# A change to a kernel

A Trainium2 kernel in raw Bass. Each change is traced through the code before it is run; then its result is given, and at the end why.

## The inputs

From the reference program:

~~~python
D_MODEL = 1024
BATCH = 1
SEQ = 1024
DEPTH = 1
DEC_BATCH = 8
DEC_SEQ = 8
PAST_LEN = 8192
PAGE_SIZE = 128
EPS = 1e-6
CONV_W = 4
LRU_WIDTH = D_MODEL
LRU_BLOCKS = 16
LRU_BLOCK = LRU_WIDTH // LRU_BLOCKS
LRU_C = 8.0
GLA_HEADS = 4
GLA_DK = D_MODEL // (2 * GLA_HEADS)
GLA_DV = D_MODEL // GLA_HEADS
GLA_RANK = 16
GLA_TAU = 16.0
GLA_CHUNK = 64
SSD_HEADS = 16
SSD_HEADDIM = D_MODEL // SSD_HEADS
SSD_WIDTH = SSD_HEADS * SSD_HEADDIM
SSD_GROUPS = 2
SSD_STATE = 64
SSD_CHUNK = 64
SSD_CONV_CH = SSD_WIDTH + 2 * SSD_GROUPS * SSD_STATE
MEM_TOKENS = 256
XA_HEADS = 4
XA_HD = D_MODEL // XA_HEADS
D_FF = 256 * (-(-(8 * D_MODEL) // (3 * 256)))
N_BRANCH = 3
IN_SIZES = (LRU_WIDTH, LRU_WIDTH,
            GLA_HEADS * GLA_DK, GLA_HEADS * GLA_DK, GLA_HEADS * GLA_DV, GLA_HEADS * GLA_DV, GLA_RANK,
            SSD_WIDTH, SSD_CONV_CH, SSD_HEADS,
            N_BRANCH * D_MODEL)
N_IN = sum(IN_SIZES)
kernel_name = 'hybrid_lru_gla_ssd_decoder_step'
~~~

The reference program's inputs, by name, type and shape:

~~~text
x_prompt: float32 [1, 1024, 1024]
x_sample: float32 [8, 8, 1024]
mem_prompt: float32 [1, 256, 1024]
state_lru_h: float32 [1, 8, 1024]
state_lru_conv: float32 [1, 8, 3, 1024]
state_gla_S: float32 [1, 8, 4, 128, 256]
state_ssd_h: float32 [1, 8, 16, 64, 64]
state_ssd_conv: float32 [1, 8, 3, 1280]
cache_mem_k: float32 [1, 8, 256, 4, 256]
cache_mem_v: float32 [1, 8, 256, 4, 256]
norm_mix: float32 [1, 1024]
w_in: float32 [1, 1024, 10528]
lru_conv_w: float32 [1, 4, 1024]
lru_conv_b: float32 [1, 1024]
lru_wa: float32 [1, 16, 64, 64]
lru_ba: float32 [1, 1024]
lru_wx: float32 [1, 16, 64, 64]
lru_bx: float32 [1, 1024]
lru_lambda: float32 [1, 1024]
w_lru_out: float32 [1, 1024, 1024]
gla_w_alpha: float32 [1, 16, 512]
gla_b_alpha: float32 [1, 512]
gla_norm: float32 [1, 256]
w_gla_out: float32 [1, 1024, 1024]
ssd_conv_w: float32 [1, 4, 1280]
ssd_conv_b: float32 [1, 1280]
ssd_dt_bias: float32 [1, 16]
ssd_a_log: float32 [1, 16]
ssd_d: float32 [1, 16]
ssd_norm: float32 [1, 1024]
w_ssd_out: float32 [1, 1024, 1024]
w_mix_out: float32 [1, 1024, 1024]
norm_xattn: float32 [1, 1024]
norm_mem: float32 [1, 1024]
w_xq: float32 [1, 1024, 1024]
w_xk: float32 [1, 1024, 1024]
w_xv: float32 [1, 1024, 1024]
w_xo: float32 [1, 1024, 1024]
norm_ffn: float32 [1, 1024]
w_ffn_gate: float32 [1, 1024, 2816]
w_ffn_up: float32 [1, 1024, 2816]
w_ffn_down: float32 [1, 2816, 1024]
norm_final: float32 [1024]
~~~

## The kernel

This version passes the check below. Parts that the changes do not touch are left out, as marked.

~~~python
from contextlib import ExitStack
import concourse.bass as bass
from concourse import mybir
F32 = mybir.dt.float32
F32R = mybir.dt.float32r
ALU = mybir.AluOpType
ACT = mybir.ActivationFunctionType
AX_X = mybir.AxisListType.X
P = 128
D = 1024
DT = D // P
LP = 1024
# ... lines 13 to 15 left out
T = LP + TS
TT = LP // P
GROUPS = [(0, 384), (384, 384), (768, 320)]
# ... lines 19 to 24 left out
CT = SCC // P
# ... lines 26 to 31 stand in the diff
WT = 1152
SLOTS = 3
GELU_C = 0.7978845608028654
C_LX, C_LG, C_Q, C_K, C_V, C_R, C_LOW = 0, 1024, 2048, 2560, 3072, 4096, 5120
C_Z, C_XBC, C_DT, C_GATE = 5136, 6160, 7440, 7456
R_CONV, R_H0, R_CW, R_CB, R_BA, R_BX, R_LAM = 0, 24, 32, 36, 37, 38, 39
R_NMIX, R_NX, R_NFFN, R_NFIN, R_NMEM, R_NSSD, R_GLA, NROW = 40, 41, 42, 43, 44, 45, 46, 47
Q_CONV, Q_CW, Q_CB, QROW = 0, 24, 28, 29
def gap_parts(b, tiles, gaps):
    parts, steps = {}, 3 * DT
    todo = [(t, g) for t in tiles for g in range(len(GROUPS))]
    at = 0
    for gap, n in gaps:
        parts[gap] = []
        while n:
            m = min(n, steps - at)
            parts[gap].append((f"og{b}_{todo[0][0]}", *todo[0], at, at + m))
            at, n = at + m, n - m
            if at == steps:
                at = 0
# ... lines 52 to 71 left out
GAPS |= gap_parts(2, range(DT), [(("q", _q, _i), 12) for _q in range(2 * TT) for _i in range(2)]
# ... lines 73 to 78 stand in the diff
                jobs.append(f"{name}:{g}")
            if first == 0 and g == 0:
                w.append(("in", C_GATE + int(name[2]) * D + t * P, f"{name}:2"))
    def banks(name, n=len(GROUPS)):
        jobs.extend(f"{name}:{g}" for g in range(n))
    def use(tiles, *names, n=len(GROUPS)):
        for name in names:
            banks(name, n)
        if len(tiles) == 2 and len(w) % SLOTS == SLOTS - 1:
            tiles = tiles[::-1]
        w.extend((*tile, f"{names[-1]}:{n - 1}") for tile in tiles)
    for c in range(TT + 1):
        if c == 2:
            jobs.extend(["pk0", "pk1"])
        banks(f"xt{c}", 2)
    def out_jobs(b, name):
        for t in range(DT):
# ... lines 96 to 104 stand in the diff
    for t in range(DT):
        if t + 1 < DT:
            use([("in", C_LX + (t + 1) * P)], f"lx{t + 1}")
# ... lines 108 to 160 left out
    banks(f"sy{q + 1}", 1)
    for i in range(2):
        gap(("s", NB + i))
# ... lines 164 to 183 stand in the diff
        if c < PAIRS:
            banks(f"sk{2 * c}", 4)
# ... lines 186 to 207 left out
WLIST, JOBS = plan()
# ... lines 209 to 218 left out
FIRST_W = {}
for _n, _tile in enumerate(WLIST):
    FIRST_W.setdefault(_tile[:2], _n)
def build(nc, ins, outs):
    I, O = ins, outs
    ctx = ExitStack()
    with ctx:
        def sb(name, shape, dt=F32):
            return ctx.enter_context(nc.sbuf_tensor(name, shape, dt))
        def sem(name):
            return ctx.enter_context(nc.semaphore(name))
# ... lines 230 to 233 left out
        def at(name, shape, dt, offset):
            return nc.alloc_sbuf_tensor_at(name, shape, dt, offset=base + offset)
        HALF = 4 * DT * T
        Hh = at("Hh", [P, DT, T], F32R, 0)
        Hl = at("Hl", [P, DT, T], F32R, HALF)
        Yh = at("Yh", [P, DT, T], F32R, 2 * HALF)
# ... lines 240 to 249 stand in the diff
        Wh = at("Wh", [P, SLOTS, DT, P], F32R, 4 * HALF + 4 * SLOTS * DT * P)
        Wr = at("Wr", [P, SLOTS, DT, P], F32, 4 * HALF)
        Wl = at("Wl", [P, SLOTS, DT, P], F32R, 4 * HALF)
        WK = sb("WK", [P, 8 * WT])
        ident = sb("ident", [P, P])
        ones = sb("ones", [P, P])
# ... lines 256 to 264 left out
        PV = sb("PV", [P, DT, NROW])
# ... lines 266 to 271 left out
        NSC = sb("NSC", [P, DT])
        LAM = sb("LAM", [P, 4, DT])
        EPSC = sb("EPSC", [P, 1])
        ST = sb("ST", [P, 48])
        def wk(i, n=WT, off=0):
            return WK[:, i * WT + off:i * WT + off + n]
        PS = ctx.enter_context(nc.psum_tensor("PS", [P, RING, 512], F32))
        PM = ctx.enter_context(nc.psum_tensor("PM", [P, 2, 512], F32))
# ... lines 280 to 314 left out
        def XW(q):
            c, g = divmod(q, 2)
# ... lines 317 to 327 stand in the diff
        Ps = at("Ps", [P, 2 * M], F32, 4 * HALF + 8 * DT * M)
        PTs = at("PTs", [P, 4, P], F32, 4 * HALF + 8 * DT * M + 8 * M)
        Os = at("Os", [P, 2 * XD], F32, 4 * HALF + 8 * DT * M + 16 * M)
# ... lines 331 to 345 left out
            return LP + LS * b - first_token(b)
# ... lines 347 to 354 stand in the diff
            return wk(1)[:, 0:T] if t % 2 == 0 else YA[:, min(t + 2, DT - 1)]
# ... lines 356 to 369 left out
        w_loaded = [sem(f"w_loaded{i}") for i in range(SLOTS)]
        w_split = sem("w_split")
        w_hi = sem("w_hi")
# ... lines 373 to 377 left out
        stored = sem("stored")
# ... lines 379 to 382 left out
        def ready(eng, name):
            i, n = JOB[name]
            eng.wait_ge(ps_ready[i], n + 1)
        def read(eng, name):
            i, n = JOB[name]
            eng.wait_ge(ps_free[i], n + 1)
        def free_bank(eng, name):
            i, n = JOB[name]
            if n:
                eng.wait_ge(ps_free[i], n)
# ... lines 393 to 411 left out
        def bank(name):
            return PS[:, JOB[name][0]]
        def done(ins, name):
            ins.then_inc(ps_ready[JOB[name][0]], 1)
# ... lines 416 to 422 stand in the diff
                sems[name] = sem(name)
            return sems[name]
# ... lines 425 to 432 left out
        def _(sp):
# ... lines 434 to 471 left out
            for n, (kind, col, _) in enumerate(WLIST):
# ... lines 473 to 479 left out
                if kind == "fd":
# ... lines 481 to 483 left out
                    sp.dma_start(dst, tile.rearrange("(k p) m -> p k m", p=P)).then_inc(w_loaded[n % SLOTS], 16)
                elif kind == "lowdt":
                    for i, start in enumerate((C_LOW, C_DT)):
                        tile = I["w_in"][0, :, start:start + 64]
                        ins = sp.dma_start(Wr[:, n % SLOTS, :, 64 * i:64 * i + 64], tile.rearrange("(k p) m -> p k m", p=P))
                        ins.then_inc(w_loaded[n % SLOTS] if i else S("dt_in"), 16)
                else:
                    tile = I[src[kind]][0, :, col:col + P]
                    sp.dma_start(Wr[:, n % SLOTS], tile.rearrange("(k p) m -> p k m", p=P)).then_inc(w_loaded[n % SLOTS], 16)
        @block.gpsimd
        def _(pool):
            chain = [0]
            def link(ins):
                chain[0] += 1
                ins.then_inc(masks, 1)
                pool.wait_ge(masks, chain[0])
# ... lines 500 to 527 left out
            def split_to(end):
                for n in range(splits[0], min(end, NW)):
# ... lines 530 to 537 stand in the diff
                splits[0] = max(splits[0], end)
            split_to(FIRST_W["in", C_Z + 7 * P] + 1 + SLOTS)
            def weight_x(q, part=None):
# ... lines 541 to 554 left out
                elif part != "skip":
                    dst = pairs(wk(5)[0:TS, g * 512:(g + 1) * 512])
                    pool.tensor_tensor(dst, x, per_head(WJ(c)), ALU.mult).then_inc(S("wx2"), 1)
# ... lines 558 to 580 left out
        def _(pe):
# ... lines 582 to 591 left out
            def fill(gap):
                for name, t, g, first, end in GAPS[gap]:
                    w = FIRST_W["in", C_GATE + int(name[2]) * D + t * P]
                    t0, n = GROUPS[g]
                    if first == 0:
                        pe.wait_ge(w_split, w + 1)
                        free_bank(pe, f"{name}:{g}")
                    for s in range(first, end):
                        L, R = ((Wh, Hh), (Wh, Hl), (Wl, Hh))[s % 3]
# ... lines 601 to 604 left out
            def project(name, w, Rh, Rl):
                pe.wait_ge(w_split, w + 1)
                for g in range(len(GROUPS)):
                    project_group(name, w, g, Rh, Rl)
            def project_by_tile(names, w, by_tile, between={}):
                pe.wait_ge(w_split, w + 2)
                for name in names:
                    for g in range(len(GROUPS)):
                        free_bank(pe, f"{name}:{g}")
                for k in range(DT):
                    if k in between:
                        between[k]()
                    pe.wait_ge(S(by_tile[0]), by_tile[1] + k + 1)
                    for j, name in enumerate(names):
                        for i, (L, R) in enumerate(((Wh, Hh), (Wh, Hl), (Wl, Hh))):
                            for g, (t0, n) in enumerate(GROUPS):
                                mm = pe.matmul(bank(f"{name}:{g}")[:, 0:n], L[:, (w + j) % SLOTS, k, :],
                                               R[:, k, t0:t0 + n], start=(k == 0 and i == 0),
# ... lines 623 to 628 stand in the diff
                for c in range(TT + 1):
# ... lines 630 to 655 left out
            def out_jobs(b, kind):
                for t in range(DT):
                    if b == 0:
                        project(f"og{b}_{t}", FIRST_W["in", C_GATE + b * D + t * P], Hh, Hl)
# ... lines 660 to 668 stand in the diff
                for k in range(DT):
                    if k % 4 == 0:
                        free_bank(pe, f"{name}:{k // 4}")
                    mm = turn(bank(f"{name}:{k // 4}")[:, k % 4 * P:(k % 4 + 1) * P], MR[:, i, k * P:(k + 1) * P], P)
                    if k % 4 == 3:
                        done(mm, f"{name}:{k // 4}")
# ... lines 675 to 695 left out
            pe.wait_ge(w_split, 2)
# ... lines 697 to 985 left out
# ... lines 986 to 1006 stand in the diff
                    free_bank(pe, f"{name}:{m}")
                    for t in range(4):
                        mm = turn(bank(f"{name}:{m}")[:, t * P:(t + 1) * P], src[:, t, m * P:(m + 1) * P], P)
                    done(mm, f"{name}:{m}")
            for t in range(DT):
                name, w = f"mx{t}", FIRST_W["mix", t * P]
                pe.wait_ge(w_split, w + 1)
                if t == 0:
                    for g in range(3):
                        free_bank(pe, f"mx0:{g}")
                    for k in range(DT):
                        pe.wait_ge(S("mi_lo"), k + 1)
# ... lines 1019 to 1022 left out
                for g in range(3):
# ... lines 1024 to 1027 left out
                    for c in range(3 * g, 3 * g + 3):
                        n = P if c < TT else TS
# ... lines 1030 to 1053 stand in the diff
                    read(pe, f"xq{DT - 1}:2")
# ... lines 1055 to 1154 left out
            for a in range(2):
                read(pe, f"xv{TT - 1}:{a}")
# ... lines 1157 to 1175 stand in the diff
                if c:
                    e = c - 1
                    pe.wait_ge(S("f_lo"), 2 * c)
                    for t in range(DT):
                        name = f"fd{e}_{t}"
                        w = FIRST_W["fd", (e, t // 4)]
                        pe.wait_ge(w_split, w + 1)
                        for g, (t0, n) in enumerate(GROUPS):
                            free_bank(pe, f"{name}:{g}")
                            for k in range(2):
                                for i, (L, R) in enumerate(((Wh, Fh), (Wh, Fl), (Wl, Fh))):
                                    lhsT = L[:, w % SLOTS].rearrange("p (k a) m -> p k (a m)", k=2)[:, k, t % 4 * P:(t % 4 + 1) * P]
                                    mm = pe.matmul(bank(f"{name}:{g}")[:, 0:n], lhsT, R[:, e % 2, k, t0:t0 + n],
                                                   start=(k == 0 and i == 0), stop=(k == 1 and i == 2))
                            done(mm, f"{name}:{g}")
# ... lines 1191 to 1197 stand in the diff
                name = f"yt{c}"
# ... lines 1199 to 1207 left out
        def _(act):
            chain = [0]
            def link(ins):
                chain[0] += 1
                ins.then_inc(act_chain, 1)
                act.wait_ge(act_chain, chain[0])
# ... lines 1214 to 1222 left out
            def store(dst, src):
                n_stores[0] += 1
                act.dma_start(dst, src).then_inc(stored, 16)
# ... lines 1226 to 1237 left out
            def copy_gates(gap):
                for name, t, g, first, end in GAPS[gap]:
# ... lines 1240 to 1246 left out
                    if g == 2:
# ... lines 1248 to 1253 stand in the diff
                    act.dma_start(merged[b, t], wk(4 + t % 2)[:, 0:T]).then_inc(S(f"m_put{t % 2}"), 16)
# ... lines 1255 to 1258 left out
                    act.dma_start(wk(2 + t % 2)[:, 0:T], merged[b - 1, t]).then_inc(S(f"m_get{t % 2}"), 16)
# ... lines 1260 to 1265 stand in the diff
                        link(act.activation(KVh[:, DT - 1, 0:D], MR[:, i], ACT.Square, accum_out=ST[:, 30 + i:31 + i]))
                    act.activation(ST[:, 30:32], ST[:, 30:32], ACT.Sqrt, bias=EPSC[:], scale=1.0 / D)\
                        .then_inc(S("act_step"), 1)
                if b > 0:
                    branch_done(act, b)
                    if b == 2:
                        act.dma_start(MR, I["mem_prompt"][0].rearrange("(m p) f -> p m f", p=P)).then_inc(S("mem_in"), 16)
                    get_gate(0)
                    get_gate(1)
                    for t in range(DT):
                        act.wait_ge(S(f"m_get{t % 2}"), 32 * ((b - 1) * DT // 2 + t // 2 + 1))
# ... lines 1277 to 1288 stand in the diff
                    else:
                        branch_done(act, b)
                    all_groups(f"og{b}_{t}", wk(t % 2), ACT.Tanh, scale=0.5)
                    if t:
                        put(t - 1)
# ... lines 1294 to 1299 stand in the diff
                if c == 0:
# ... lines 1301 to 1308 left out
            def roots_x(c):
# ... lines 1310 to 1314 left out
                act.activation(ST[0:n, c:c + 1], ST[0:n, c:c + 1], ACT.Sqrt, bias=EPSC[0:n],
                               scale=1.0 / D).then_inc(S("x_std"), 1)
# ... lines 1317 to 1325 left out
            act.activation(LAM[:, 0], LAM[:, 0], ACT.Exp, scale=-1.0).then_inc(S("act_step"), 1)
# ... lines 1327 to 1346 left out
            for t in range(DT):
                act.activation(wk(6)[:, 0:T], GB(t), ACT.Square).then_inc(S("g_sq"), 1)
# ... lines 1349 to 1354 left out
                act.activation(wk(2)[:, 0:T], wk(2)[:, 0:T], ACT.Exp, bias=NSC[:, t:t + 1],
                               scale=NSC[:, t:t + 1]).then_inc(S("a"), 1)
                all_groups(f"li{t}", wk(4), ACT.Tanh, bias=SC[:, t, 2:3], scale=0.5)
                act.wait_ge(S("g_inner"), t + 1)
                act.activation(wk(6)[:, 0:T], wk(6)[:, 0:T], ACT.Tanh, scale=GELU_C).then_inc(S("g_tanh"), 1)
                act.wait_ge(S("u_var"), t + 1)
                act.activation(wk(3)[:, 0:T], wk(3)[:, 0:T], ACT.Sqrt, scale=0.25).then_inc(S("u_mult"), 1)
# ... lines 1362 to 1670 left out
            act.wait_ge(stored, 16 * n_stores[0])
# ... lines 1672 to 1686 left out
            act.activation(YI[1][0:TS], PM[0:TS, 1, :], ACT.Copy).then_inc(S("act_step"), 1)
# ... lines 1688 to 1700 left out
            def load_xt(t):
                cols = slice(t * P, (t + 1) * P)
                act.dma_start(XT[:, t % 2, 0:TT], I["x_prompt"][0, :, cols].rearrange("(c p) f -> p c f", p=P))\
# ... lines 1704 to 1778 stand in the diff
            def probs(c):
# ... lines 1780 to 1784 left out
                for h in range(XH):
                    ins = act.activation(Pr(c)[0:n, h * M:(h + 1) * M],
                                         bank(f"{name}:{h // 2}")[0:n, h % 2 * M:(h % 2 + 1) * M], ACT.Exp, bias=ST[0:n, 32 + 4 * (c % 2) + h:33 + 4 * (c % 2) + h],
                                         scale=XD ** -0.5,
# ... lines 1789 to 1863 left out
            for k in range(DT):
# ... lines 1865 to 1874 stand in the diff
                    name = f"fg{c}_{i}"
# ... lines 1876 to 1879 left out
                    act.activation(wk(q % 4)[:, 0:T], wk(4 + q % 2)[:, 0:T], ACT.Tanh, scale=0.5).then_inc(S("f_th"), 1)
                    act.wait_ge(S("f_h"), q + 1)
# ... lines 1882 to 1884 left out
            for t in range(DT):
# ... lines 1886 to 1892 stand in the diff
            act.wait_ge(S("nrm_rs"), 1)
            for c in range(TT + 1):
# ... lines 1895 to 1898 left out
                for a in range(2):
                    ready(act, f"{name}:{a}")
                    freed(act.activation(wk(c % 2)[0:n, 512 * a:512 * a + 512], bank(f"{name}:{a}")[0:n], ACT.Copy,
                                         scale=ST[0:n, c:c + 1]), f"{name}:{a}")
# ... lines 1903 to 1908 left out
            act.wait_ge(stored, 16 * n_stores[0])
        @block.vector
        def _(dve):
            chain = [0]
            def link(ins):
                chain[0] += 1
                ins.then_inc(dve_chain, 1)
                dve.wait_ge(dve_chain, chain[0])
            def stt(out, in0, scalar, in1, op0, op1):
                return dve.scalar_tensor_tensor(out=out, in0=in0, scalar=scalar, in1=in1, op0=op0, op1=op1)
            MUL, ADD, SUB = ALU.mult, ALU.add, ALU.subtract
            def lo_sum(t):
                dve.wait_ge(S("mi_hi"), t + 1)
                dve.tensor_tensor(Hl[:, t], wk(4 + t % 2)[:, 0:T], Hh[:, t].bitcast(F32), SUB).then_inc(S("mi_lo"), 1)
            def scale_memory():
                dve.wait_ge(S("act_step"), STEP["mem_std"])
                link(dve.reciprocal(ST[:, 30:32], ST[:, 30:32]))
                for i in range(2):
                    dve.tensor_scalar(MR[:, i], MR[:, i], ST[:, 30 + i:31 + i], None, MUL).then_inc(S("mem_scaled"), 1)
            def weigh_memory():
                ready(dve, "mt1:1")
                for i in range(2):
                    name = f"mt{i}"
                    for a in range(2):
                        ready(dve, f"{name}:{a}")
                        ins = dve.tensor_tensor(MRT[:, i, 4 * a:4 * a + 4],
                                                bank(f"{name}:{a}").rearrange("p (k m) -> p k m", k=4),
# ... lines 1936 to 1941 stand in the diff
# ... lines 1942 to 1954 left out
                    else:
                        dve.wait_ge(S(f"m_get{t % 2}"), 32 * ((b - 1) * DT // 2 + t // 2 + 1))
# ... lines 1957 to 1967 stand in the diff
                                 (seqs(dst), lambda k: xin_s[:, :, k:k + LS])):
                    link(dve.tensor_scalar(out, src(0), taps[0], bias, MUL, ADD))
# ... lines 1970 to 1974 left out
            dve.memset(EPSC[:], EPS).then_inc(S("dve_step"), 1)
# ... lines 1976 to 2035 left out
            for t in range(DT):
# ... lines 2037 to 2044 left out
                stt(TZ, U, 1.0, TZ, ADD, MUL).then_inc(S("u_var"), 1)
# ... lines 2046 to 2359 left out
            scale_y(q + 1)
# ... lines 2361 to 2385 stand in the diff
            for k in range(1, DT):
# ... lines 2387 to 2400 stand in the diff
                if c >= 2:
                    read(dve, f"xs{c - 2}:1")
                mx = ST[0:n, 32 + 4 * (c % 2):36 + 4 * (c % 2)]
# ... lines 2404 to 2407 left out
                dve.tensor_scalar(mx, mx, -(XD ** -0.5), None, MUL).then_inc(S("x_max"), 1)
            def probs(c):
# ... lines 2410 to 2415 left out
                dve.tensor_tensor(p, p, bc(sums, M), MUL).then_inc(S("x_p"), 1)
# ... lines 2417 to 2432 left out
            def sample_maxima(j):
# ... lines 2434 to 2436 left out
                dve.tensor_scalar(mx, mx, -(XD ** -0.5), None, MUL).then_inc(S("sp_max"), 1)
            def sample_probs(j):
# ... lines 2439 to 2442 left out
                dve.tensor_tensor(p, p, bc(sums, M), MUL).then_inc(S("sp_p"), 1)
# ... lines 2444 to 2488 left out
            for k in range(DT):
# ... lines 2490 to 2498 stand in the diff
            for c in range(FC + 1):
                for i in range(2 if c < FC else 0):
                    q = 2 * c + i
                    h = wk(q % 4)[:, 0:T]
                    z = wk(4 + q % 2)[:, 0:T]
# ... lines 2504 to 2510 stand in the diff
                        name = f"fu{c}_{i}:{g}"
                        ready(dve, name)
# ... lines 2513 to 2519 stand in the diff
                    for t in range(DT):
                        add_to_x(f"fd{c - 1}_{t}", t)
                        if c == FC and t:
                            gain(t - 1)
                            if t >= 2:
# ... lines 2525 to 2531 stand in the diff
         ("p_gla_S", (1, 1, GH, DK, DV)), ("p_ssd_h", (1, 1, SH, HD, NS)), ("p_ssd_conv", (1, 1, HIST, SCC)),
         ("p_mem_k", (1, 1, M, XH, XD)), ("p_mem_v", (1, 1, M, XH, XD)), ("s_lru_h", (1, NB, D)),
# ... lines 2534 to 2541 left out
def kernel(**inputs):
# ... lines 2543 to 2549 left out
    outs = {name: nc.dram_tensor(f"out_{name}", shape, F32, kind="ExternalOutput").ap() for name, shape in _OUTS}
# ... lines 2551 to 2553 left out
~~~

## The check

Each version is built for the chip and then run in the instruction-level simulator with its race detector on. The run must end, and the outputs must be finite and agree with the reference within bounds. A version can fail by a data race, a semaphore race, a deadlock, NaN or inf, wrong values, a read of memory that it has not written, or a refusal by the build. The simulator fills memory that was never written with NaN and refuses most reads of bytes that still belong to an earlier tile. The race detector takes semaphore waits and drains, with what follows from them, as order. Queue order serves between TensorE's matmuls and transposes, except in the row-tile case below; on another engine it does not order a compute instruction's write after an earlier compute instruction's read, whatever the distance. It also counts as data races, when nothing orders them, two engines on one PSUM bank and 32-partition quadrant, reads included; two matmuls from different row tiles of one tiling mode into one bank and quadrant; and two Pool instructions in which different Q7 cores both read or both write the same 16 partitions, the cores being counted from each operand's start partition. A wait on an engine's compute instruction covers its earlier compute instructions. Most reads of SBUF or PSUM bytes last written under another tensor's name are refused, padding included.

## Change 1, to the kernel above

~~~diff
--- before.py
+++ after.py
@@ -26,6 +26,9 @@
 M = 256
 XH, XD = 4, 256
 PAIRS = NB // 2
+MEM_JOBS = [(kind, t) for kind in ("mk", "mv") for t in range(DT)]
+MEM_BEHIND = [f"ob2_{t}" for t in range(2, DT - 1)] + [f"mx{t}" for t in range(DT)] + [f"xq{t}" for t in range(1, 4)]
+MEM_JOB = dict(zip(MEM_BEHIND, MEM_JOBS))
 FF = 2816
 FT = FF // P
 FC = FT // 2
@@ -73,6 +76,10 @@
                   + [(("s", _b), 12) for _b in range(NB)] + [(("s", NB), 48), (("s", NB + 1), 48)])
 def plan():
     w, jobs = [], []
+    def memory(behind):
+        if behind in MEM_JOB:
+            kind, t = MEM_JOB[behind]
+            use([("x" + kind[1], t * P)], f"{kind}{t}", n=1)
     def gap(key):
         for name, t, g, first, end in GAPS[key]:
             if first == 0:
@@ -96,9 +103,11 @@
             if b == 0:
                 use([("in", C_GATE + b * D + t * P)], f"og{b}_{t}")
             use([(name, t * P)], f"ob{b}_{t}")
-            if b == 2 and t == 3:
-                banks("mt0", 2)
-                banks("mt1", 2)
+            if b == 2:
+                if t == 0:
+                    banks("mt0", 2)
+                    banks("mt1", 2)
+                memory(f"ob2_{t}")
     use([("in", C_LX)], "lx0")
     use([("in", C_LG)], "lg0")
     jobs[-6:] = [f"{name}:{g}" for g in range(3) for name in ("lx0", "lg0")]
@@ -164,20 +173,16 @@
     out_jobs(2, "ssd_out")
     for t in range(DT):
         use([("mix", t * P)], f"mx{t}")
-        use([("xk", t * P)], f"mk{t}", n=1)
-    for t in range(DT):
-        use([("xv", t * P)], f"mv{t}", n=1)
-        if t == 0:
-            banks("kt0", 2)
-        if t == 1:
-            banks("xn")
-        if t == 2:
-            banks("kt1", 2)
-        if t == 3:
+        if t == DT - 1:
             banks("vt0", 2)
-    banks("vt1", 2)
+        memory(f"mx{t}")
+        if t in (1, 3):
+            banks(f"kt{t // 2}", 2)
     for t in range(DT):
         use([("xq", t * P)], f"xq{t}")
+        memory(f"xq{t}")
+        if t == 4:
+            banks("vt1", 2)
     banks("xs0", 2)
     for c in range(TT):
         banks(f"xp{c}", 2)
@@ -240,10 +245,12 @@
         Yl = at("Yl", [P, DT, T], F32R, 3 * HALF)
         YA = at("YA", [P, 2 * DT, T], F32, 2 * HALF)
         X = at("X", [P, DT, T], F32, 2 * HALF)
-        XT = at("XT", [P, 2, TT + 1, P], F32, 3 * HALF + 24 * D)
-        MNh = at("MNh", [P, DT, M], F32R, 3 * HALF)
-        MNl = at("MNl", [P, DT, M], F32R, 3 * HALF + 4 * DT * M)
-        KM = at("KM", [P, 2, D], F32, 3 * HALF + 8 * DT * M)
+        XT = at("XT", [P, 2, TT + 1, P], F32, 3 * HALF)
+        KM = at("KM", [P, 2, D], F32, 3 * HALF + 8 * (TT + 1) * P)
+        MNh = at("MNh", [P, DT, M], F32R, 4 * HALF - 8 * DT * M)
+        MNl = at("MNl", [P, DT, M], F32R, 4 * HALF - 4 * DT * M)
+        MAh = at("MAh", [P, DT, M], F32R, 4 * (DT - 2) * T)
+        MAl = at("MAl", [P, DT, M], F32R, HALF + 4 * (DT - 2) * T)
         Q = at("Q", [P, DT, T], F32, 3 * HALF)
         Fh = at("Fh", [P, 2, 2, T], F32R, 3 * HALF)
         Fl = at("Fl", [P, 2, 2, T], F32R, 3 * HALF + 16 * T)
@@ -317,11 +324,11 @@
             if g == 0:
                 return Yhf[:, 4:8, c * P:(c + 1) * P]
             return wk(5, 512, 512).rearrange("p (k w) -> p k w", k=4)
-        VF = wk(7, D).rearrange("p (k m) -> p k m", k=4)
+        VF = wk(0, D).rearrange("p (k m) -> p k m", k=4)
         MV = WK[:, 2 * WT:2 * WT + 2 * D].rearrange("p (m f) -> p m f", m=2)
         MR = WK[:, 6 * WT:6 * WT + 2 * D].rearrange("p (m f) -> p m f", m=2)
         MRT = WK[:, 6 * WT:6 * WT + 2 * D].rearrange("p (m k t) -> p m k t", m=2, k=DT)
-        KT_m = WK[:, 0:DT * M].rearrange("p (k m) -> p k m", k=DT)
+        KT_m = WK[:, 6 * WT:6 * WT + DT * M].rearrange("p (k m) -> p k m", k=DT)
         KVh = at("KVh", [P, DT, T], F32, 0)
         KVl = at("KVl", [P, DT, T], F32, HALF)
         KTs = at("KTs", [P, 2, DT, M], F32, 4 * HALF)
@@ -347,8 +354,8 @@
         def Pr(c):
             return wk(4 + c % 2, D)
         def PrT(c):
-            return wk(6 + c % 2, D).rearrange("p (k t) -> p k t", k=DT)
-        SQ = wk(6)[:, 0:T]
+            return wk(c % 2, D).rearrange("p (k t) -> p k t", k=DT)
+        SQ = [wk(i)[:, 0:T] for i in (1, 6, 6)]
         NSUM, NSQ = DT + 1, DT + 2
         SUM_GROUPS = [(0, 512), (512, 512), (1024, 64)]
         def XC(t):
@@ -416,7 +423,6 @@
         def freed(ins, name):
             ins.then_inc(ps_free[JOB[name][0]], 1)
         n_stores = [0]
-        n_kv = [0]
         sems = {}
         def S(name):
             if name not in sems:
@@ -530,8 +536,7 @@
                     pool.wait_ge(w_loaded[n % SLOTS], 16 * (n // SLOTS + 1))
                     if WLIST[n][0] == "lowdt":
                         pool.wait_ge(S("dt_in"), 16)
-                    if WLIST[n][0] != "xv":
-                        pool.tensor_copy(Wh[:, n % SLOTS], Wr[:, n % SLOTS]).then_inc(w_hi, 1)
+                    pool.tensor_copy(Wh[:, n % SLOTS], Wr[:, n % SLOTS]).then_inc(w_hi, 1)
                     pool.wait_ge(w_hi, n + 1)
                     pool.tensor_tensor(Wl[:, n % SLOTS], Wr[:, n % SLOTS], Wh[:, n % SLOTS].bitcast(F32),
                                        ALU.subtract).then_inc(w_split, 1)
@@ -623,6 +628,20 @@
                                                stop=(k == DT - 1 and i == 2))
                                 if k == DT - 1 and i == 2:
                                     done(mm, f"{name}:{g}")
+            def project_memory(behind, Rh, Rl):
+                if behind not in MEM_JOB:
+                    return
+                kind, t = MEM_JOB[behind]
+                name, w = f"{kind}{t}:0", FIRST_W["x" + kind[1], t * P]
+                pe.wait_ge(w_split, w + 1)
+                pe.wait_ge(S("mem_hi"), 2 if Rh is MAh else 3)
+                pe.wait_ge(S("mem_lo"), 2 if Rh is MAh else 3)
+                free_bank(pe, name)
+                for k in range(DT):
+                    for i, (L, R) in enumerate(((Wh, Rh), (Wh, Rl), (Wl, Rh))):
+                        mm = pe.matmul(bank(name)[:, 0:M], L[:, w % SLOTS, k, :], R[:, k, :],
+                                       start=(k == 0 and i == 0), stop=(k == DT - 1 and i == 2))
+                done(mm, name)
             def project_tokens(name, w, Ah=Hh, Al=Hl):
                 pe.wait_ge(w_split, w + 2)
                 slots = slice(w % SLOTS, w % SLOTS + 2) if w % SLOTS < SLOTS - 1 else slice(0, SLOTS, SLOTS - 1)
@@ -660,9 +679,11 @@
                     if t == 0:
                         branch_done(pe, b)
                     project(f"ob{b}_{t}", FIRST_W[kind, t * P], Yh, Yl)
-                    if b == 2 and t == 3:
-                        turn_memory(0)
-                        turn_memory(1)
+                    if b == 2:
+                        if t == 0:
+                            turn_memory(0)
+                            turn_memory(1)
+                        project_memory(f"ob2_{t}", MAh, MAl)
             def turn_memory(i):
                 name = f"mt{i}"
                 pe.wait_ge(S("mem_scaled"), 2)
@@ -986,21 +1007,6 @@
             turn_y(q + 1)
             fill(("s", NB + 1))
             out_jobs(2, "ssd_out")
-            def sum_up(i, name):
-                for g, (t0, n) in enumerate(GROUPS):
-                    pe.wait_ge(S("nrm_sum"), NSUM * i + DT - 2 + g + 1)
-                    free_bank(pe, f"{name}:{g}")
-                    done(pe.matmul(bank(f"{name}:{g}")[:, 0:n], ones[:], SQ[:, t0:t0 + n], start=True, stop=True),
-                         f"{name}:{g}")
-            def project_memory(name, w):
-                name = f"{name}:0"
-                pe.wait_ge(w_split, w + 1)
-                free_bank(pe, name)
-                for k in range(DT):
-                    for i, (L, R) in enumerate(((Wh, MNh), (Wh, MNl), (Wl, MNh))):
-                        mm = pe.matmul(bank(name)[:, 0:M], L[:, w % SLOTS, k, :], R[:, k, :],
-                                       start=(k == 0 and i == 0), stop=(k == DT - 1 and i == 2))
-                done(mm, name)
             def turn_kv(name, src, last):
                 read(pe, f"{last}:0")
                 for m in range(2):
@@ -1030,24 +1036,27 @@
                         mm = pe.matmul(bank(f"{name}:{g}")[:, c % 3 * P:c % 3 * P + n], XT[0:n, t % 2, c, :],
                                        ident[0:n, 0:n], start=False, stop=True, skip_group_check=True)
                     done(mm, f"{name}:{g}")
-                pe.wait_ge(S("mem_lo"), 2)
-                project_memory(f"mk{t}", FIRST_W["xk", t * P])
-            for t in range(DT):
+                if t == DT - 1:
+                    turn_kv("vt0", VF, "mv3")
+                project_memory(f"mx{t}", MNh, MNl)
+                if t in (1, 3):
+                    turn_kv(f"kt{t // 2}", KT_m[:, 2 * t - 2:2 * t + 2], f"mk{2 * t + 1}")
+            def sum_norm(i, parts):
+                for part in parts:
+                    t0, n = SUM_GROUPS[part]
+                    pe.wait_ge(S("nrm_sum"), NSUM * (i + 1))
+                    if part == 2:
+                        pe.wait_ge(S("nrm_std"), 3 * i + 1)
+                    pe.matmul(PM[:, part % 2, 0:n], ones[:], SQ[i][:, t0:t0 + n], start=True, stop=True)\
+                        .then_inc(S("nrm_mm"), 1)
+            project_by_tile(("xq0", "xq1"), FIRST_W["xq", 0], ("nrm_lo", 0),
+                            {3: lambda: sum_norm(0, (0, 1)), 5: lambda: sum_norm(0, (2,))})
+            for t in range(1, DT):
+                if t > 1:
+                    project(f"xq{t}", FIRST_W["xq", t * P], Hh, Hl)
+                project_memory(f"xq{t}", MNh, MNl)
                 if t == 4:
-                    read(pe, "vt0:1")
-                project_memory(f"mv{t}", FIRST_W["xv", t * P])
-                if t == 0:
-                    turn_kv("kt0", KT_m[:, 0:4], "mk3")
-                if t == 1:
-                    sum_up(0, "xn")
-                if t == 2:
-                    turn_kv("kt1", KT_m[:, 4:8], f"mk{DT - 1}")
-                if t == 3:
-                    turn_kv("vt0", VF, "mv3")
-            turn_kv("vt1", VF, f"mv{DT - 1}")
-            project_by_tile(("xq0", "xq1"), FIRST_W["xq", 0], ("nrm_lo", 0))
-            for t in range(2, DT):
-                project(f"xq{t}", FIRST_W["xq", t * P], Hh, Hl)
+                    turn_kv("vt1", VF, f"mv{DT - 1}")
             def scores(c):
                 name = f"xs{c}"
                 if c == 0:
@@ -1157,19 +1166,11 @@
             read(pe, f"sw{PAIRS - 1}:0")
             for t in range(DT):
                 project(f"xo{t}", FIRST_W["xo", t * P], Hh, Hl)
-            def sum_norm(parts):
-                for i in parts:
-                    t0, n = SUM_GROUPS[i]
-                    pe.wait_ge(S("nrm_sum"), NSUM * 2)
-                    if i == 2:
-                        pe.wait_ge(S("nrm_std"), 1)
-                    pe.matmul(PM[:, i % 2, 0:n], ones[:], SQ[:, t0:t0 + n], start=True, stop=True)\
-                        .then_inc(S("nrm_mm"), 1)
             for c in range(FC + 1):
                 if c < FC:
                     if c == 0:
                         project_by_tile(("fg0_0", "fu0_0"), FIRST_W["fg", 0], ("nrm_lo", DT),
-                                        {3: lambda: sum_norm((0, 1)), 5: lambda: sum_norm((2,))})
+                                        {3: lambda: sum_norm(1, (0, 1)), 5: lambda: sum_norm(1, (2,))})
                     for i in range(1 if c == 0 else 0, 2):
                         for kind in ("fg", "fu"):
                             project(f"{kind}{c}_{i}", FIRST_W[kind, (2 * c + i) * P], Hh, Hl)
@@ -1191,7 +1192,7 @@
             pe.wait_ge(S("nrm_sum"), NSUM * 3)
             for c in range(TT + 1):
                 n = P if c < TT else TS
-                mm = pe.matmul(PM[0:n, 0, c:c + 1], SQ[:, c * P:c * P + n], ones[:, 0:1], start=True, stop=True)
+                mm = pe.matmul(PM[0:n, 0, c:c + 1], SQ[2][:, c * P:c * P + n], ones[:, 0:1], start=True, stop=True)
             mm.then_inc(S("nrm_mm"), 1)
             for c in range(TT + 1):
                 n = P if c < TT else TS
@@ -1248,6 +1249,15 @@
                         for i in range(3):
                             read(act, f"{name}:{i}")
                         act.dma_start(gates[0, t], stage(t)).then_inc(S(f"m_put{t % 2}"), 16)
+            def copy_product(behind):
+                kind, t = MEM_JOB[behind]
+                if (kind, t) == ("mv", 4):
+                    ready(act, "vt0:1")
+                dst = KT_m[:, t] if kind == "mk" else VF[:, t % 4]
+                ready(act, f"{kind}{t}:0")
+                if (kind, t) == ("mk", 0):
+                    act.wait_ge(S("mem_lo"), 2)
+                freed(act.activation(dst, bank(f"{kind}{t}:0")[:, 0:M], ACT.Copy), f"{kind}{t}:0")
             def out_jobs(b):
                 def put(t):
                     act.wait_ge(S("m_new"), b * DT + t + 1)
@@ -1260,6 +1270,11 @@
                 def hi_sum(t):
                     act.wait_ge(S("m_new"), b * DT + t + 1)
                     act.activation(Hh[:, t], wk(4 + t % 2)[:, 0:T], ACT.Copy).then_inc(S("mi_hi"), 1)
+                def mem_hi():
+                    for i in range(2):
+                        for a in range(2):
+                            read(act, f"mt{i}:{a}")
+                        act.activation(MAh[:, :, i * P:(i + 1) * P], MRT[:, i], ACT.Copy).then_inc(S("mem_hi"), 1)
                 def memory_root():
                     act.wait_ge(S("mem_in"), 16)
                     for i in range(2):
@@ -1277,12 +1292,17 @@
                         act.activation(wk(t % 2)[:, 0:T], wk(t % 2)[:, 0:T], ACT.Tanh, scale=0.5).then_inc(S("og_th"), 1)
                         if t and b == 1:
                             put(t - 1)
-                        elif t:
+                        elif t and t < DT - 1:
                             hi_sum(t - 1)
                         if t and t + 1 < DT:
                             get_gate(t + 1)
-                        if b == 2 and t == 1:
-                            memory_root()
+                        if b == 2:
+                            if t == 0:
+                                memory_root()
+                            if t == 1:
+                                mem_hi()
+                            if f"ob2_{t - 1}" in MEM_JOB:
+                                copy_product(f"ob2_{t - 1}")
                 for t in range(DT if b == 0 else 0):
                     if t >= 2:
                         read(act, f"ob{b}_{t - 2}:2")
@@ -1294,6 +1314,11 @@
                 if b < 2:
                     put(DT - 1)
                     return
+                ready(act, f"ob2_{DT - 1}:2")
+                act.wait_ge(S("mem_lo"), 2)
+                act.activation(MNh[:], MAh[:], ACT.Copy).then_inc(S("mem_hi"), 1)
+                act.wait_ge(S("mem_hi"), 3)
+                hi_sum(DT - 2)
                 hi_sum(DT - 1)
             for c in range(3):
                 act.dma_start(XS(c), x_rows(c)).then_inc(S(f"x_in{c}"), 16)
@@ -1704,75 +1729,55 @@
                     .then_inc(S(f"xt_in{t % 2}"), 16)
                 act.dma_start(XT[0:TS, t % 2, TT], I["x_sample"].rearrange("b l f -> (b l) f")[:, cols])\
                     .then_inc(S(f"xt_in{t % 2}"), 16)
-            ready(act, f"ob2_{DT - 1}:2")
             load_xt(0)
             load_xt(1)
             def square(i, k):
                 if k >= 3:
                     act.wait_ge(S("nrm_sum"), NSUM * i + k - 2)
                 if k < DT - 1:
-                    act.activation(wk(4 + k % 2)[:, 0:T] if k else SQ, X[:, k], ACT.Square).then_inc(S("nrm_sq"), 1)
+                    act.activation(wk(4 + k % 2)[:, 0:T] if k else SQ[i], X[:, k], ACT.Square).then_inc(S("nrm_sq"), 1)
                     return
                 for t0, n in GROUPS:
                     act.activation(wk(4 + k % 2)[:, t0:t0 + n], X[:, k, t0:t0 + n], ACT.Square).then_inc(S("nrm_sq"), 1)
-            def roots(name):
-                for g, (t0, n) in enumerate(GROUPS):
-                    ready(act, f"{name}:{g}")
-                    freed(act.activation(SQ[:, t0:t0 + n], bank(f"{name}:{g}")[:, 0:n], ACT.Sqrt, bias=EPSC[:],
-                                         scale=1.0 / D), f"{name}:{g}")
-            for i in range(2):
-                for a in range(2):
-                    read(act, f"mt{i}:{a}")
-                act.activation(MNh[:, :, i * P:(i + 1) * P], MRT[:, i], ACT.Copy).then_inc(S("mem_hi"), 1)
-            def copy_product(name, dst):
-                ready(act, f"{name}:0")
-                freed(act.activation(dst, bank(f"{name}:0")[:, 0:M], ACT.Copy), f"{name}:0")
+            def roots(i):
+                for part, (t0, n) in enumerate(SUM_GROUPS):
+                    act.wait_ge(S("nrm_mm"), 3 * i + part + 1)
+                    act.activation(SQ[i][:, t0:t0 + n], PM[:, part % 2, 0:n], ACT.Sqrt, bias=EPSC[:], scale=1.0 / D)\
+                        .then_inc(S("nrm_std"), 1)
             def hi_scaled(k, row):
                 act.activation(Hh[:, k], X[:, k], ACT.Copy, scale=PV[:, k, row:row + 1]).then_inc(S("nrm_hi"), 1)
+            def copy_turned_kv(name, dst):
+                for m in range(2):
+                    ready(act, f"{name}:{m}")
+                    freed(act.activation(dst[:, m], bank(f"{name}:{m}"), ACT.Copy), f"{name}:{m}")
             for t in range(DT):
                 all_groups(f"mx{t}", X[:, t], ACT.Copy)
                 if t + 2 < DT:
                     load_xt(t + 2)
-                if t == 0:
-                    act.wait_ge(S("mem_lo"), 2)
+                if t == 1:
+                    act.wait_ge(S("mi_lo"), DT)
                 square(0, t)
-                copy_product(f"mk{t}", KT_m[:, t])
-            def hi_weights(n):
-                act.wait_ge(w_loaded[n % SLOTS], 16 * (n // SLOTS + 1))
-                act.wait_ge(w_hi, n)
-                act.activation(Wh[:, n % SLOTS], Wr[:, n % SLOTS], ACT.Copy).then_inc(w_hi, 1)
-            def copy_turned_kv(name, dst):
-                for m in range(2):
-                    ready(act, f"{name}:{m}")
-                    freed(act.activation(dst[:, m], bank(f"{name}:{m}"), ACT.Copy), f"{name}:{m}")
-            w0 = FIRST_W["xv", 0]
-            for t in range(SLOTS):
-                hi_weights(w0 + t)
-            for t in range(DT):
-                if t == 4:
-                    ready(act, "vt0:1")
-                copy_product(f"mv{t}", VF[:, t % 4])
-                if t + SLOTS < DT:
-                    hi_weights(w0 + t + SLOTS)
-                hi_scaled(t, R_NX)
-                if t == 0:
-                    copy_turned_kv("kt0", KM[:, :, 0:512])
-                if t == 1:
-                    roots("xn")
-                if t == 2:
-                    copy_turned_kv("kt1", KM[:, :, 512:D])
-                    for m in range(2):
-                        read(act, f"kt0:{m}")
-                        read(act, f"kt1:{m}")
-                    store(O["p_mem_k"][0, 0].rearrange("(m p) h d -> p m (h d)", p=P), KM[:])
+                if t == DT - 1:
+                    hi_scaled(0, R_NX)
+                    copy_turned_kv("vt0", MV[:, :, 0:512])
+                copy_product(f"mx{t}")
+                if t in (1, 3):
+                    copy_turned_kv(f"kt{t // 2}", KM[:, :, t // 2 * 512:t // 2 * 512 + 512])
                 if t == 3:
-                    copy_turned_kv("vt0", MV[:, :, 0:512])
+                    for i in range(4):
+                        read(act, f"kt{i // 2}:{i % 2}")
+                    act.dma_start(O["p_mem_k"][0, 0].rearrange("(m p) h d -> p m (h d)", p=P), KM[:])\
+                        .then_inc(S("mem_in"), 16)
+            for k in range(1, DT):
+                hi_scaled(k, R_NX)
+            roots(0)
+            for t in range(1, 4):
+                copy_product(f"xq{t}")
             copy_turned_kv("vt1", MV[:, :, 512:D])
-            for m in range(2):
-                read(act, f"vt0:{m}")
-                read(act, f"vt1:{m}")
+            for i in range(4):
+                read(act, f"vt{i // 2}:{i % 2}")
             store(O["p_mem_v"][0, 0].rearrange("(m p) h d -> p m (h d)", p=P), MV)
-            n_kv[0] = n_stores[0]
+            act.wait_ge(S("mem_in"), 32)
             for t in range(DT):
                 for g in range(len(GROUPS)):
                     read(act, f"xq{t}:{g}")
@@ -1865,10 +1870,7 @@
                 hi_scaled(k, R_NFFN)
                 if k == 2:
                     square(1, DT - 1)
-            for i, (t0, n) in enumerate(SUM_GROUPS):
-                act.wait_ge(S("nrm_mm"), i + 1)
-                act.activation(SQ[:, t0:t0 + n], PM[:, i % 2, 0:n], ACT.Sqrt, bias=EPSC[:], scale=1.0 / D)\
-                    .then_inc(S("nrm_std"), 1)
+            roots(1)
             for c in range(FC):
                 for i in range(2):
                     q = 2 * c + i
@@ -1886,7 +1888,7 @@
                 for g in range(3):
                     read(act, f"fd{FC - 1}_{t}:{g}")
                 square(2, t)
-            act.wait_ge(S("nrm_mm"), 4)
+            act.wait_ge(S("nrm_mm"), 7)
             act.activation(ST[:, 0:TT], PM[:, 0, 0:TT], ACT.Sqrt, bias=EPSC[:], scale=1.0 / D)
             act.activation(ST[0:TS, TT:TT + 1], PM[0:TS, 0, TT:TT + 1], ACT.Sqrt, bias=EPSC[0:TS], scale=1.0 / D)\
                 .then_inc(S("nrm_std"), 1)
@@ -1936,6 +1938,8 @@
                                                 PV[:, 4 * a:4 * a + 4, R_NMEM:R_NMEM + 1].broadcast_to([P, 4, P]), MUL)
                         freed(ins, f"{name}:{a}")
             def out_jobs(b):
+                if b == 2:
+                    scale_memory()
                 for t in range(DT):
                     th = wk(t % 2)
                     for g, (t0, n) in enumerate(GROUPS):
@@ -1957,11 +1961,15 @@
                         stt(wk(4 + t % 2)[:, 0:T], th[:, 0:T], 0.5, wk(2 + t % 2)[:, 0:T], MUL, ADD)\
                             .then_inc(S("m_new"), 1)
                     if b == 2:
-                        lo_sum(t)
-                        if t == 2:
-                            scale_memory()
-                        if t == 3:
+                        if t < DT - 2:
+                            lo_sum(t)
+                        if t == 0:
                             weigh_memory()
+                            for i in range(2):
+                                dve.wait_ge(S("mem_hi"), i + 1)
+                                dve.tensor_tensor(MAl[:, :, i * P:(i + 1) * P], MRT[:, i],
+                                                  MAh[:, :, i * P:(i + 1) * P].bitcast(F32), SUB)\
+                                    .then_inc(S("mem_lo"), 1)
             def conv(xin_p, xin_s, dst, taps, bias, hist, tail):
                 link(dve.tensor_copy(xin_s[:, :, 0:HIST], hist))
                 for out, src in ((dst[:, 0:LP], lambda k: xin_p[:, k:k + LP]),
@@ -2361,25 +2369,26 @@
             split_y(q)
             split_y(q + 1)
             out_jobs(2)
-            for i in range(2):
-                dve.wait_ge(S("mem_hi"), i + 1)
-                dve.tensor_tensor(MNl[:, :, i * P:(i + 1) * P], MRT[:, i],
-                                  MNh[:, :, i * P:(i + 1) * P].bitcast(F32), SUB).then_inc(S("mem_lo"), 1)
+            ready(dve, f"ob2_{DT - 1}:2")
+            dve.tensor_copy(MNl[:], MAl[:]).then_inc(S("mem_lo"), 1)
+            dve.wait_ge(S("mem_lo"), 3)
+            for t in range(DT - 2, DT):
+                lo_sum(t)
             def add_square(i, k):
                 if k >= 2:
                     dve.wait_ge(S("nrm_sum"), NSUM * i + k - 1)
                 if k < DT - 1:
                     dve.wait_ge(S("nrm_sq"), NSQ * i + k + 1)
-                    dve.tensor_tensor(SQ, SQ, wk(4 + k % 2)[:, 0:T], ADD).then_inc(S("nrm_sum"), 1)
+                    dve.tensor_tensor(SQ[i], SQ[i], wk(4 + k % 2)[:, 0:T], ADD).then_inc(S("nrm_sum"), 1)
                     return
                 for g, (t0, n) in enumerate(GROUPS):
                     dve.wait_ge(S("nrm_sq"), NSQ * i + k + g + 1)
-                    dve.tensor_tensor(SQ[:, t0:t0 + n], SQ[:, t0:t0 + n], wk(4 + k % 2)[:, t0:t0 + n], ADD)\
+                    dve.tensor_tensor(SQ[i][:, t0:t0 + n], SQ[i][:, t0:t0 + n], wk(4 + k % 2)[:, t0:t0 + n], ADD)\
                         .then_inc(S("nrm_sum"), 1)
-            def inverses(name):
-                for g, (t0, n) in enumerate(GROUPS):
-                    read(dve, f"{name}:{g}")
-                    link(dve.reciprocal(SQ[:, t0:t0 + n], SQ[:, t0:t0 + n]))
+            def inverses(i):
+                for part, (t0, n) in enumerate(SUM_GROUPS):
+                    dve.wait_ge(S("nrm_std"), 3 * i + part + 1)
+                    link(dve.reciprocal(SQ[i][:, t0:t0 + n], SQ[i][:, t0:t0 + n]))
             def lo_scaled(i, k, row):
                 dve.wait_ge(S("nrm_hi"), DT * i + k + 1)
                 stt(Hl[:, k], X[:, k], PV[:, k, row:row + 1], Hh[:, k].bitcast(F32), MUL, SUB).then_inc(S("nrm_lo"), 1)
@@ -2387,14 +2396,13 @@
                 add_square(0, k)
             for k in range(DT):
                 lo_scaled(0, k, R_NX)
-                if k == 3:
-                    inverses("xn")
-            dve.wait_ge(stored, 16 * n_kv[0])
+            inverses(0)
+            dve.wait_ge(S("mem_in"), 32)
             for t in range(DT):
                 for g, (t0, n) in enumerate(GROUPS):
                     name = f"xq{t}:{g}"
                     ready(dve, name)
-                    freed(dve.tensor_tensor(Q[:, t, t0:t0 + n], bank(name)[:, 0:n], SQ[:, t0:t0 + n], MUL), name)
+                    freed(dve.tensor_tensor(Q[:, t, t0:t0 + n], bank(name)[:, 0:n], SQ[0][:, t0:t0 + n], MUL), name)
             def maxima(c):
                 n = P if c < TT else TS
                 name = f"xs{c}"
@@ -2490,9 +2498,7 @@
                 lo_scaled(1, k, R_NFFN)
                 if k == 2:
                     add_square(1, DT - 1)
-            for i, (t0, n) in enumerate(SUM_GROUPS):
-                dve.wait_ge(S("nrm_std"), i + 1)
-                link(dve.reciprocal(SQ[:, t0:t0 + n], SQ[:, t0:t0 + n]))
+            inverses(1)
             def gain(t):
                 dve.wait_ge(S("nrm_sq"), 2 * NSQ + (t + 1 if t < DT - 1 else NSQ))
                 dve.tensor_scalar(X[:, t], X[:, t], PV[:, t, R_NFIN:R_NFIN + 1], None, MUL).then_inc(S("gained"), 1)
@@ -2504,7 +2510,7 @@
                     for g, (t0, n) in enumerate(GROUPS):
                         name = f"fg{c}_{i}:{g}"
                         ready(dve, name)
-                        freed(dve.tensor_tensor(z[:, t0:t0 + n], bank(name)[:, 0:n], SQ[:, t0:t0 + n], MUL), name)
+                        freed(dve.tensor_tensor(z[:, t0:t0 + n], bank(name)[:, 0:n], SQ[1][:, t0:t0 + n], MUL), name)
                     dve.wait_ge(S("f_th"), q + 1)
                     link(stt(h, h, 1.0, z, ADD, MUL))
                     for g, (t0, n) in enumerate(GROUPS):
@@ -2513,7 +2519,7 @@
                         freed(stt(h[:, t0:t0 + n], h[:, t0:t0 + n], 0.5, bank(name)[:, 0:n], MUL, MUL), name)
                     for g in range(3):
                         read(dve, f"fu{c}_{i}:{g}")
-                    dve.tensor_tensor(h, h, SQ, MUL).then_inc(S("f_h"), 1)
+                    dve.tensor_tensor(h, h, SQ[1], MUL).then_inc(S("f_h"), 1)
                     dve.wait_ge(S("f_hi"), q + 1)
                     dve.tensor_tensor(Fl[:, c % 2, i], h, Fh[:, c % 2, i].bitcast(F32), SUB).then_inc(S("f_lo"), 1)
                 if c:
@@ -2525,7 +2531,7 @@
                                 add_square(2, t - 1)
             add_square(2, DT - 1)
             gain(DT - 1)
-            dve.wait_ge(S("nrm_std"), 4)
+            dve.wait_ge(S("nrm_std"), 7)
             dve.reciprocal(ST[:, 0:TT], ST[:, 0:TT])
             dve.reciprocal(ST[0:TS, TT:TT + 1], ST[0:TS, TT:TT + 1]).then_inc(S("nrm_rs"), 1)
 _OUTS = [("y_prompt", (1, LP, D)), ("y_sample", (NB, LS, D)), ("p_lru_h", (1, 1, D)), ("p_lru_conv", (1, 1, HIST, D)),
~~~

### Trace

1. Hunks in order.
 - Lists: `MEM_BEHIND` has 5 + 8 + 3 = 16 entries against 16 `MEM_JOBS`: mk0..mk4 behind ob2_2..6, mk5..7 behind mx0..2, mv0..4 behind mx3..7, mv5..7 behind xq1..3.
 - Plan: mt moves to ob2_0; kt0, kt1, vt0, vt1 move; xn goes.
 - Addresses: XT, KM, MNh, MNl move; MAh, MAl are new over Hh[6:8], Hl[6:8].
 - WK: VF to wk(0), KT_m to wk(6..7), PrT to wk(0/1), SQ[0] to wk(1).
 - `n_kv` goes. Pool makes every Wh.
 - PE: `project_memory` per place, `sum_norm(i, parts)` in PM.
 - ACT: `copy_product`, `mem_hi`, moved root and stores. The K store counts on `mem_in`, the V store on `stored`.
 - DVE: MAl, MNl copy, late `lo_sum`, `inverses(i)`, `wait_ge(S("mem_in"), 32)`, final nrm_std 7.

2. Addresses. HALF = 4·8·1088 = 34816. Offsets from 3·HALF: XT 0..9216, KM 9216..17408, MNh 18432..26624, MNl 26624..34816. Disjoint. MAh runs 26112..34304, inside Hh[6:8].

3. Job order, plan against PE. At ob2_0 both give ob2_0, mt0, mt1. At mx7 both give mx7, vt0, mv4. At mx1: mx1, mk6, kt0; at mx3: mx3, mv0, kt1. At xq: xq0, xq1, mv5, xq2, mv6, xq3, mv7, xq4, vt1. These agree, and `use([("x" + kind[1], t * P)], ...)` matches `FIRST_W["x" + kind[1], t * P]`.

4. Does moving `scale_memory` ahead of the DVE loop deadlock? It waits for `memory_root`, which ACT now runs at t = 0 after a gate DMA and the tanh, with nothing printed there from DVE's loop. At t = 0 DVE makes m_new, then `lo_sum(0)` waits for mi_hi 1. ACT gives that at t = 1 in `hi_sum(0)`, before `mem_hi`. `mem_hi` needs mt freed by `weigh_memory`, which follows `lo_sum(0)`. MAl then waits for mem_hi 1 and 2. No cycle. The square's write to KVh[7] needs the og2 fill finished on PE; ACT's `copy_gates_by_group` call for that gap is left out, so only this ordering stays unseen.

5. MAh against Hh. ACT writes `hi_sum(0..5)` in the loop. After it come `ready(act, f"ob2_{DT - 1}:2")`, covering mk0..4 on PE, and mem_lo 2, covering DVE's reads of MAh. It then copies to MNh and waits for mem_hi 3 before `hi_sum(6)`. DVE mirrors this with mem_lo 3 before `lo_sum(6)`. The two full T-wide sums rewrite all of Hh[6:8] and Hl[6:8] under the right names. MNh over Yl follows ob2_7. Closed.

6. With `lo_sum(6)` gone from the loop, can m_new at t = 7 overwrite wk(5) while `lo_sum(5)` still reads it on DVE? The final stt reads th, whose preceding DVE group writes follow `lo_sum(5)`; some wait must cover that read-after-write, but those lines are left out. ACT's read in `hi_sum(5)` is covered by mi_hi 6.

7. KT_m over MRT: the first copy, mk0, waits `act.wait_ge(S("mem_lo"), 2)`, so DVE's MRT reads are over, and DVE had waited on ACT's own. SQ[0] = wk(1) is first written after m_new 24, past the th read. At t = 1 `act.wait_ge(S("mi_lo"), DT)` frees wk(4) and wk(5). VF ends at float 1024, below wk(1) at 1152.

8. VF reuse: mv4 goes to VF[:, 0] after `ready(act, "vt0:1")`, so the turns have read it. vt1 waits on mv7 freed. `hi_scaled(0, R_NX)` at t = 7 follows all mx7 groups, so Hh[0] is no longer read by PE.

9. Norm counts. nrm_sum gives 6 + 3 = 9 a round, nrm_sq 7 + 3 = 10. nrm_mm is 3, 6, then 7; nrm_std is 3, 6, then 7. Part 2 of round 0 reuses PM bank 0 after nrm_std 1; round 1 after 4. At k = 5 PE waits on ACT's first root, which needs only the k = 3 matmul and earlier ACT work. No hang.

10. Q over the old buffers. Q[0:4] ends at offset 17408, exactly XT and KM. DVE waits `S("mem_in"), 32`: 16 from the memory load, already waited before the K store, and 16 from the store. Q[4] begins inside MNh's neighbourhood at 17408..21760; DVE writes it after xq4, which PE issues after mv7, the last reader of MNh. Closed.

11. PrT(1) = wk(1) replaces SQ[0]: scores follow `read(pe, f"xq{DT - 1}:2")`, so DVE's last Q product is past. SQ[1] = wk(6) comes after the scores that read KT_m. Closed.

12. What went with the removed wait `dve.wait_ge(stored, 16 * n_kv[0])`? It covered both stores, K from KM and V from MV. K has its replacement. V is `store(O["p_mem_v"]..., MV)`, whose `act.dma_start(dst, src).then_inc(stored, 16)` counts on `stored`. MV is WK floats 2·1152..2·1152 + 2048, that is wk(2) and part of wk(3).

13. Who writes wk(2) next? The feed-forward: `act.activation(wk(q % 4)[:, 0:T], wk(4 + q % 2)[:, 0:T], ACT.Tanh, ...)`. At q = 0 wk(0), q = 1 wk(1), q = 2 wk(2), q = 3 wk(3). DVE then rewrites h there. This needs the V store's read to be finished.

14. Is anything else a wait for it? `act.wait_ge(S("mem_in"), 32)` right after the V store names the K store's semaphore, so it says nothing of V. The printed waits on `stored` in ACT are one before `load_xt`, too early, and the last line of ACT, too late. Before the change DVE's wait held back Q, so every later ACT, PE and DVE instruction followed V's completion. PE's reads of MV order nothing about the DMA. The Trainium skill's DMA page says that DMAs on one queue are not ordered by it and that the completion semaphore is the ordering a kernel author has, so later ACT DMAs do not close it either. Lines 1789 to 1863 are left out; a `stored` wait there would close it, and none is printed.

15. Remaining: Pool now makes Wh for xv too, so `w_hi` counts one per n and `wait_ge(w_hi, n + 1)` holds. ACT's `hi_weights` and its waits go together. The F32R-to-F32R copies on ACT and DVE keep already rounded values; the Trainium skill does not say that such an operand is refused.

16. Weighing. Layout, job order, counts and bank use close on the printed lines, save the unseen parts of steps 4 and 6. The open fault is the p_mem_v DMA reading wk(2..3) with no wait before the feed-forward tanh at q = 2 writes wk(2). It is an unordered read and write of SBUF on every schedule, whatever the distance in time. A data race is forecast, with the reservation that ACT's attention lines are partly unseen.

Verdict before the run: it fails with a data race (chance of passing: 27 in 100).

### Result

The version failed with a data race.

~~~text
RaceCondition: Single-core race (core 0)
WRITE(WK) without proper synchronization with prior op READ(WK) that updates stored to 176, but this WRITE only waited on stored >= 160. The prior op is SDMA packets on HWDGE queue of Activation (qActDynamicHW) engines 0,1,2,3,4,5,6,7,8,9,10,11,12,13,14,15 (#289 on engine 0).
Prior Instruction I-23092 : ACT DMACopy wait:S[ps_free4]>=119 out=[dt.float32@out_p_mem_v_set:[[1024, 128], [131072, 2], [1, 1024]]] in=[dt.float32@WK_set+2304:[[9216, 128], [1024, 2], [1, 1024]]] queue=qActDynamicHW mode=Copy oob_is_err=True cce_op=AluOpType.bypass single_packet=False ant_dge_precooked=True  update:S[stored]+=16
Current Instruction I-23384 : ACT Activation wait:S[ps_free0]>=146 out=[dt.float32@WK_set+2304:[[9216, 128], [1, 1088]]] in=[dt.float32@WK_set+4608:[[9216, 128], [1, 1088]], 0, 0.5, 0] func=ActivationFunctionType.Tanh  update:S[f_th]++1
~~~

## Trying a fix

Step 14 found it: the prior op is the p_mem_v store, reading WK from float 2304 = 2·1152 and taking stored to 176. The current one is the q = 2 tanh into wk(2), backed only by stored >= 160. A wait for that eleventh store is missing.

~~~diff
--- before.py
+++ after.py
@@ -1778,4 +1778,5 @@
                 read(act, f"vt{i // 2}:{i % 2}")
             store(O["p_mem_v"][0, 0].rearrange("(m p) h d -> p m (h d)", p=P), MV)
+            act.wait_ge(stored, 16 * n_stores[0])
             act.wait_ge(S("mem_in"), 32)
             for t in range(DT):
~~~

ACT now waits for stored 176 before any later write, and DVE's writes of h in wk(2) and wk(3) follow f_th. The wait stands directly behind the store, so no later store can fill its count, and it needs only issued DMAs, so no deadlock arises. The counts of the norms are unchanged. What remains is a later fault in the feed-forward or in values that this race hid. Chance of passing: 85 in 100.

The patched version passed the check.

The run confirms that the race on WK is gone and that no further fault shows in the check; it was not run on a chip. The patch cures the fault: ACT waits for the store's full count before its later writes. It gives up the overlap of the V store with ACT's attention work.

## Why change 1 failed

The rule is from the DMA page of the Trainium skill: the completion semaphore is the ordering that a kernel author has. That the store was issued earlier on ACT's own queue does not hold back a later ACT instruction that writes the bytes the store reads. Before the change `dve.wait_ge(stored, 16 * n_kv[0])` protected these lines, because DVE's Q products and all that depended on them stood behind both memory stores. A chip lacks the order too; p_mem_v would be damaged if the store were still reading then (not run), though much work lies between.

The trace in hindsight. The forecast of the trace was right, and by the real cause; steps 12 and 13 hold, and so does the finding of step 14. One argument of step 14 is false as a general rule: that later ACT DMAs cannot close the race because one queue does not order them. Within one ring, that is one queue of one DMA engine, a later packet's write comes after an earlier packet's read. A wait for a later ACT DMA that writes on every engine the store uses would therefore also have ordered the store's reads before the tanh. The message shows that no such order was in force here. Steps 4 and 6 rested on left-out lines, and step 14 on lines 1789 to 1863; the message settles that no sufficient `stored` wait stands before the tanh. The pass of the patched version indicates that the open points in steps 4 and 6 do no harm under the check, as does the F32R copy left open in step 15.

To carry over. When one wait on a shared DMA count is replaced by a wait on another semaphore, list every transfer the old count covered. For each, find what now orders it, directly or through other waits, before the next write of its source buffer and before the next read or write of its destination.
